# A change to a kernel

A Trainium2 kernel in raw Bass. Each change is traced through the code before it is run; then its result is given, and at the end why.

## The inputs

From the reference program:

~~~python
D_MODEL = 1024
BATCH = 1
SEQ = 512
DEPTH = 2
N_MIXERS = 2
N_A = (DEPTH + 1) // 2
N_B = DEPTH // 2
HG_EXPAND = 128
HG_HEADS = D_MODEL // 128
HG_FDIM = HG_HEADS * HG_EXPAND
HG_VDIM = D_MODEL // HG_HEADS
HG_CHUNK = 64
FOX_HEAD_DIM = 64
FOX_HEADS = D_MODEL // FOX_HEAD_DIM
FOX_BLOCK = 128
D_FF = 4 * D_MODEL
N_MOD = 6
EPS = 1e-6
kernel_name = "hybrid_hgrn2_fox_adaln_block"
_drawn_inputs = setup_inputs
def setup_inputs(seed: int = 0) -> dict:
    key = jax.random.key(seed)
    ks = jax.random.split(key, 20)
    D, F = D_MODEL, HG_FDIM
    nrm = jax.random.normal
    return {
        "x": nrm(ks[0], (BATCH, SEQ, D), jnp.float32),
        "c": nrm(ks[1], (BATCH, D), jnp.float32),
        "w_mod": nrm(ks[2], (DEPTH, D, N_MOD * D), jnp.float32) * (0.5 * D ** -0.5),
        "b_mod": nrm(ks[3], (DEPTH, N_MOD * D), jnp.float32) * 0.02,
        "norm1_w": 1.0 + 0.05 * nrm(ks[4], (DEPTH, D), jnp.float32),
        "norm2_w": 1.0 + 0.05 * nrm(ks[5], (DEPTH, D), jnp.float32),
        "hg_w_in": nrm(ks[6], (N_A, D, 2 * F + 2 * D), jnp.float32) * D ** -0.5,
        "hg_w_out": nrm(ks[7], (N_A, D, D), jnp.float32) * D ** -0.5,
        "hg_lb": 0.5 * nrm(ks[8], (DEPTH + 1, F), jnp.float32),
        "hg_gn_w": 1.0 + 0.05 * nrm(ks[9], (N_A, HG_VDIM), jnp.float32),
        "fox_w_in": nrm(ks[10], (N_B, D, 4 * D + FOX_HEADS), jnp.float32) * D ** -0.5,
        "fox_b_f": jax.random.uniform(ks[11], (N_B, FOX_HEADS), jnp.float32, 1.0, 4.0),
        "fox_qn_w": 1.0 + 0.05 * nrm(ks[12], (N_B, FOX_HEAD_DIM), jnp.float32),
        "fox_kn_w": 1.0 + 0.05 * nrm(ks[13], (N_B, FOX_HEAD_DIM), jnp.float32),
        "fox_w_out": nrm(ks[14], (N_B, D, D), jnp.float32) * D ** -0.5,
        "mlp_w1": nrm(ks[15], (DEPTH, D, D_FF), jnp.float32) * D ** -0.5,
        "mlp_w2": nrm(ks[16], (DEPTH, D_FF, D), jnp.float32) * D_FF ** -0.5,
        "final_w": 1.0 + 0.05 * nrm(ks[17], (D,), jnp.float32),
    }
def setup_inputs(seed=0):
    import zlib
    import numpy as np
    out = dict(_drawn_inputs(seed))
    spreads = {}
    factors = {'norm1_w': 3.949,
     'hg_lb': 8.0,
     'hg_gn_w': 4.854,
     'fox_qn_w': 21.494,
     'fox_kn_w': 8.0,
     'norm2_w': 4.5}
    for name, (base, spread) in spreads.items():
        noise = np.random.default_rng([zlib.crc32(name.encode()), seed]).standard_normal(out[name].shape)
        drawn = base * np.exp(spread * noise) if base else spread * noise
        out[name] = __import__('jax').numpy.asarray(drawn.astype(out[name].dtype))
    for name, factor in factors.items():
        out[name] = (out[name] * factor).astype(out[name].dtype)
    return out
~~~

## The kernel

This version passes the check below. Parts that the changes do not touch are left out, as marked.

~~~python
import numpy as np
import concourse.bass as bass
import concourse.mybir as mybir
from concourse.alu_op_type import AluOpType as ALU
from contextlib import ExitStack
F32 = mybir.dt.float32
F32R = mybir.dt.float32r
BF16 = mybir.dt.bfloat16
U8 = mybir.dt.uint8
ACT = mybir.ActivationFunctionType
AX = mybir.AxisListType
P = 128
T = 512
TT = T // P
D = 1024
KT = D // P
EPS = 1e-6
HEADS = 16
DH = 64
GROUPS = 4
GH = 2
FH = 4
GW = D // GROUPS
FF = 4 * D
HALF = FF // 2 // P
Q_IN, Q_OUT, Q_MLP = 0, 8, 10
LAYER_QUADS = 26
QUADS = 2 * LAYER_QUADS
C_N1, C_N2, C_FIN, C_LB, C_GN, C_QN, C_KN, C_BF, C_BMOD = 0, 16, 32, 40, 64, 65, 66, 67, 68
C_C = C_BMOD + 96
C_ALL = C_C + 8
SH1, SC1, G1, SH2, SC2, G2 = (8 * i for i in range(6))
MASKED = 8
SPLITS = 9
SCALES = 3
POOL_LOWS = 6
QX = P + P // 2
def build(nc, x_t, stream, mod_rows, w_forget, params, out_t):
    keep = ExitStack()
    with keep:
        def sem(name):
            return keep.enter_context(nc.semaphore(name))
        def sb(name, shape, dt, ctx=keep):
            return ctx.enter_context(nc.sbuf_tensor(name, shape, dt))
        x = sb("x", [P, KT, T], F32)
        raw = sb("raw", [P, 4, D], F32)
        whi = sb("whi", [P, 4, D], F32R)
        wlo = sb("wlo", [P, 4, D], F32R)
        par = sb("par", [P, C_ALL], F32)
        mod = sb("mod", [P, 96], F32)
        gain = sb("gain", [P, 4 * KT], F32)
        small = sb("small", [P, 64], F32)
        dots = sb("dots", [P, 4], F32)
        csil = sb("csil", [P, KT], F32)
# ... lines 55 to 58 left out
        mhalf = sb("mhalf", [P, 32], F32)
        ssq = sb("ssq", [P, 64], F32)
        rst = sb("rst", [P, 64], F32)
# ... lines 62 to 77 left out
        modf = sb("modf", [P, 2 * KT, D], F32, head0)
# ... lines 79 to 114 left out
        fscr = nc.dram_tensor("negf", [HEADS, T], F32).ap()
        banks = keep.enter_context(nc.psum_tensor("bank03", [P, 4 * T], F32))
        c_bank = banks[:, 0:2 * T]
        ps = [banks[:, T * i:T * i + T] for i in range(4)]
        ps += [keep.enter_context(nc.psum_tensor(f"bank{i}", [P, T], F32)) for i in range(4, 8)]
        raw_in = [sem(f"raw_in{i}") for i in range(4)]
        w_hi, w_lo = sem("w_hi"), sem("w_lo")
        pe_blk = sem("pe_blk")
        x_in = [sem(f"x_in{i}") for i in range(4)]
        par_in, wf_in = sem("par_in"), sem("wf_in")
        modf_in = [sem(f"modf_in{i}") for i in range(2 * KT)]
        mod_in = [sem(f"mod_in{i}") for i in range(2)]
        mod_used = sem("mod_used")
        mod_set = sem("mod_set")
        consts = sem("consts")
        masked = sem("masked")
        cact, c_bc, cb_in = sem("cact"), sem("c_bc"), sem("cb_in")
        sq0, add0, sq0_used = sem("sq0"), sem("add0"), sem("sq0_used")
        scale_mul, scale_sum = sem("scale_mul"), sem("scale_sum")
        dv = sem("dv")
        gp, q_odd = sem("gp"), sem("q_odd")
        ac = sem("ac")
        lb_mx, lb_ex = sem("lb_mx"), sem("lb_ex")
        x_sq, x_upd = sem("x_sq"), sem("x_upd")
        x_acc = sem("x_acc")
        pe_half = sem("pe_half")
        n_sum, n_var, n_rst, n_bc = (sem(n) for n in ("n_sum", "n_var", "n_rst", "n_bc"))
        h_32, x_n = sem("h_32"), sem("x_n")
        h_t, h_hi, h_lo = (sem(n) for n in ("h_t", "h_hi", "h_lo"))
        ev_q, ev_f, ev_v, ev_g = (sem(n) for n in ("ev_q", "ev_f", "ev_v", "ev_g"))
        kf = sem("kf")
        lvl, sel, qup, kup, kread = (sem(n) for n in ("lvl", "sel", "qup", "kup", "kread"))
# ... lines 147 to 150 left out
        ff_r, ff_sq, ff_hi, ff_lo = (sem(n) for n in ("ff_r", "ff_sq", "ff_hi", "ff_lo"))
        f_w, f_wl, f_pe, f_ln, f_out, f_dram = (
            sem(n) for n in ("f_w", "f_wl", "f_pe", "f_ln", "f_out", "f_dram"))
        f_bc = [sem(f"f_bc{i}") for i in range(2)]
        fx_q, fx_v, fx_g = (sem(n) for n in ("fx_q", "fx_v", "fx_g"))
        fss = sem("fss")
        f_gate = sem("f_gate")
        f_var, f_rst, f_nrm, f_tr, f_te, f_lo = (
            sem(n) for n in ("f_var", "f_rst", "f_nrm", "f_tr", "f_te", "f_lo"))
        s_pe, s_ns, s_p, s_n, s_tr, s_pt, s_pv, s_o = (
            sem(n) for n in ("s_pe", "s_ns", "s_p", "s_n", "s_tr", "s_pt", "s_pv", "s_o"))
        fy_t, fy_hi, fy_lo = (sem(n) for n in ("fy_t", "fy_hi", "fy_lo"))
        out_t_ready, out_done = sem("out_t_ready"), sem("out_done")
        TH = T // 2
        NORM0_BANKS = ps[2:4]
        OUT_UPD, MLP_UPD, LAST_UPD = 12, 8, 10
        UPD_AT = [0, 12, 20, 30, 42, 50]
        SQ_AT = {1: 0, 2: 12, 3: 22, 4: 34}
        ADD_AT = {1: 0, 2: 9, 3: 16, 4: 25}
        SUMS_BANK = {1: (0, 6), 2: (2, 3), 3: (0, 6), 4: (2, 3)}
        SPREAD_BANK = {1: (4, 5), 2: (2, 3), 3: (4, 5), 4: (2, 3)}
        def from_w_out(n):
            return n in (1, 3)
        def part(th):
            return slice(TH * th, TH * th + TH)
        def norm_at(n, th):
            return 2 * n + th
        def h_at(n, th, k):
            return KT + 2 * KT * (n - 1) + KT * th + k + 1
        def squares_at(n, th):
            return SQ_AT[n] + ((8, 12) if from_w_out(n) else (8, 10))[th]
        def adds_at(n, th):
            return ADD_AT[n] + ((6, 9) if from_w_out(n) else (6, 7))[th]
        def t_buf(th, k):
            i = (KT * th + k) % 4
            return scr[i // 2][:, part(i % 2)]
        UNITS = FH * TT
        full = [[0, 1]] + [[i] for i in range(2, 10)] + [[10, 11], [12, 13], [14, 15]]
        HALVES = [full] * (GROUPS - 1) + [[[0, 1], [2], [3]] + [[]] * 9]
        ENDS = [[[i // 2 for i in slot if i % 2] for slot in step] for step in HALVES]
        FHALVES = [[[u] for u in range(UNITS)]] * (GROUPS - 1) + [[[0], [1], [2], [], [3]] + [[]] * (UNITS - 5)]
        FENDS = [[[i // 2 for i in slot if i % 2] for slot in step] for step in FHALVES]
        TURN_ORDER = [(0, 0), (0, 1), (1, 0), (1, 1)]
        TURN_AT = {2: (0, 1, 1), 10: (1, 0, 0), 12: (1, 0, 1), 14: (1, 1, 0)}
        TURN_BANKS = [(3, 7, 6, 7)] + [(6, 4, 5, 6)] * (GROUPS - 2) + [(6, 4, 5, 5)]
        def unit(u):
            return u // (2 * TT), u // 2 % TT, u % 2
        def turns_done(s, f, w):
            return 4 * s + TURN_ORDER.index((f, w)) + 1
        def turn_of(s, u):
            if (s, u) == (0, 0):
                return 0, 1, 0
            if u not in TURN_AT:
                return None
            ahead, f, w = TURN_AT[u]
            return (s + ahead, f, w) if s + ahead < GROUPS else None
        def turn_bank(s, f, w):
            return TURN_BANKS[s][TURN_ORDER.index((f, w))]
        def dense_of(s, b):
            if s < 0:
                return "qkv"[b // 2 - 1], b % 2, (4, 6, 1)[b // 2 - 1]
            if s == GROUPS - 1:
                return "g", b % 2, 6
            return "qkgv"[b // 2], b % 2, (4, 6, 4, 6)[b // 2]
        EARLY = KT - KT // GROUPS
        HPIECES = [0, 0, 0, 3, 3, 3, 2, 2, 2, 3, 3, 3]
        FPIECES = [0, 0, 0, 2, 0, 2, 1, 2, 1, 2, 1, 2, 1, 2, 1, 2]
        V, S, G, PE = nc.vector, nc.scalar, nc.gpsimd, nc.tensor
        def tile(t, i):
            return t[:, bass.ds(i, 1), :].rearrange("p o n -> p (o n)")
        def col(t, i):
            return t[:, bass.ds(i, 1)]
        def cols(t, i):
            return t[:, P * i:P * (i + 1)]
        def level_bank(j):
            return ps[2 * j]
        def pairs_of_tiles(j, first, end):
            return level_pair(j).rearrange("p (a n) -> p a n", a=2)[:, :, 0:2 * QX].rearrange(
                "p a (b n) -> p a b n", b=2)[:, :, :, first:end]
        def level_pair(j):
            return banks[:, 2 * T * j:2 * T * j + 2 * T]
        def second_halves(t, m):
            return t.rearrange("p (b h m) -> p b h m", h=2, m=m)[:, :, 1, :]
        def ended(s, slot, ends):
            s_, slot = (s, slot - 1) if slot else (s - 1, len(ends[0]) - 1)
            return [(s_, b) for b in ends[s_][slot]] if s_ >= 0 else []
        block = keep.enter_context(nc.Block())
        @block.sync
        def _(sp):
            sp.dma_start(par[:, :], params).then_inc(par_in, 16)
            for i in range(4):
                sp.dma_start(x[:, 2 * i:2 * i + 2, :], x_t[:, 2 * i:2 * i + 2, :]).then_inc(x_in[i], 16)
            def first_rows(m):
                sp.dma_start(modf[:, m, :], mod_rows[m]).then_inc(modf_in[m], 16)
            def weight(quad, j):
                sp.dma_start(raw[:, j, :], stream[bass.ds(quad * 4 + j, 1)].rearrange("b p n -> (b p) n")
                             ).then_inc(raw_in[j], 16)
            def modulation(m, s):
                sp.wait_ge(mod_used, m - 1)
                sp.dma_start(mring[:, s, :], mod_rows[bass.ds(m + 16, 1)].rearrange("b p n -> (b p) n")
                             ).then_inc(mod_in[s], 16)
# ... lines 252 to 258 left out
            for j in range(4):
                sp.wait_ge(w_lo, j + 1)
                weight(1, j)
                if j < 2:
                    sp.dma_start(mring[:, j, :], mod_rows[16 + j]).then_inc(mod_in[j], 16)
                else:
                    modulation(j, j % 2)
            def both(first, end, ahead):
                with sp.Fori(first, end) as q:
                    for j in range(4):
                        sp.wait_ge(w_lo, (q - 1) * 4 + j + 1)
                        weight(q, j)
                        modulation((q - ahead) * 4 + j, j % 2)
            def alone(first, end):
                with sp.Fori(first, end) as q:
                    for j in range(4):
                        sp.wait_ge(w_lo, (q - 1) * 4 + j + 1)
                        weight(q, j)
# ... lines 277 to 287 left out
        def _(act):
            def hi_ahead(quad, j):
                act.wait_ge(pe_blk, quad * 4 + j + 1)
                act.wait_ge(raw_in[j], quad * 16 + 32)
                S.activation(whi[:, j, :], raw[:, j, :], ACT.Copy).then_inc(w_hi, 1)
            def upper(n, th, first, end, h, shift):
                for k in range(first, end):
                    act.wait_ge(h_t, h_at(n, th, k))
                    S.activation(h[0][:, k, part(th)], t_buf(th, k), ACT.Identity,
                                 bias=mod[:, shift + k:shift + k + 1]).then_inc(h_hi, 1)
            def upper_32(n, first, end, h, shift):
                for k in range(first, end):
                    at = KT + POOL_LOWS * (n // 2) + k + 1
                    act.wait_ge(h_t, h_at(n, 0, k))
                    S.activation(t_buf(0, k), t_buf(0, k), ACT.Identity,
                                 bias=mod[:, shift + k:shift + k + 1]).then_inc(h_32, 1)
                    act.wait_ge(h_32, at)
                    S.activation(h[0][:, k, part(0)], t_buf(0, k), ACT.Copy).then_inc(h_hi, 1)
            def square(n, upd, i, add, t, cols_, dst):
                act.wait_ge(x_upd, upd)
                act.wait_ge(x_acc, add)
                S.activation(dst[:, cols_], x[:, t, cols_], ACT.Square).then_inc(x_sq, 1)
            def square_half(n, th, t):
                r, full_ = (0, 4) if from_w_out(n) else (2, 6)
                upd = UPD_AT[r + 3 * (n > 2)] + full_ + (KT - full_) * th + t - full_ + 1
                add = ADD_AT[n] + full_ - 1 + (KT - full_ - 1) * th + t - full_
                square(n, upd, 0, add, t, part(th), sqb)
# ... lines 315 to 326 left out
            def first_hi(j):
                act.wait_ge(raw_in[j], 16)
                S.activation(whi[:, j, :], raw[:, j, :], ACT.Copy).then_inc(w_hi, 1)
            def upper_0(k):
                act.wait_ge(h_t, k + 1)
                act.wait_ge(x_n, k + 1)
                if k >= 2:
                    act.wait_ge(h_lo, k - 1)
                else:
                    act.wait_ge(n_sum, 1)
                S.activation(scr[k % 2][:, :], xn[:, k, :], ACT.Identity, scale=gain[:, k:k + 1],
                             bias=mod[:, SH1 + k:SH1 + k + 1]).then_inc(h_32, 1)
                act.wait_ge(h_32, k + 1)
                S.activation(h0[0][:, k, :], scr[k % 2][:, :], ACT.Copy).then_inc(h_hi, 1)
# ... lines 341 to 352 left out
            def odd_columns(g, j):
                act.wait_ge(qup, 18 * g + j + 1)
                S.activation(qx[:, j, :, P:QX],
                             second_halves(hq[:, j, :], 1).rearrange("p (t b) o -> p t (b o)", t=TT), ACT.Copy
                             ).then_inc(q_odd, 1)
# ... lines 358 to 477 left out
            L = LAYER_QUADS
            def forget(g):
                act.dma_start(fb[:, FH * (g % 2):FH * (g % 2) + FH, :],
                              fscr[FH * g:FH * g + FH, :].partition_broadcast(P)).then_inc(f_bc[g % 2], 16)
# ... lines 482 to 504 left out
            def fox_hi(s, b):
                n = 4 * L + 6 + 8 * s + b
                hi_ahead(n // 4, n % 4)
            def exponents(s, u):
                n, c = P * (unit(u)[1] + 1), UNITS * s + u
                act.wait_ge(s_ns, c + 1)
                if c >= 2:
                    act.wait_ge(s_tr, c - 1)
                S.activation(prob[:, u % 2, 0:n], scr[u % 2][:, 0:n], ACT.Exp, scale=-1.0,
                             bias=small[:, c:c + 1], accum_out=den[:, c:c + 1]).then_inc(s_p, 1)
            def gates(s):
                act.wait_ge(fx_g, 2 * s + 2)
                S.activation(gs[:, :, :], gs[:, :, :], ACT.Sigmoid).then_inc(f_gate, 1)
            def turned_out(s, f, w):
                act.wait_ge(f_tr, turns_done(s, f, w))
                S.activation(qk_hi[w][:, f, :], ps[turn_bank(s, f, w)][:, :], ACT.Copy,
                             scale=(qkw[:, 0:1], par[:, C_KN:C_KN + 1])[w]).then_inc(f_te, 1)
            def y_upper(s):
                for f in range(2):
                    act.wait_ge(fy_t, 2 * s + f + 1)
                    S.activation(y1[0][:, 2 * s + f, :], (acc, sqb)[f][:, :], ACT.Copy).then_inc(fy_hi, 1)
# ... lines 526 to 528 left out
            act.wait_ge(f_pe, 1)
            S.activation(gs[:, 0, :], ps[0][:, :], ACT.Abs, bias=par[:, C_BF:C_BF + 1]).then_inc(ac, 1)
            act.wait_ge(ac, 1)
            S.activation(gs[:, 0, :], gs[:, 0, :], ACT.Exp, scale=-1.0).then_inc(ac, 1)
# ... lines 533 to 570 left out
        def _(pool):
            G.memset(ident[:, :], 0.0).then_inc(gp, 1)
            G.memset(mhalf[:, :], -0.5).then_inc(gp, 1)
            G.memset(meand[:, 0:1], 1.0 / D)
            G.memset(meand[:, 1:2], 1.0 / P)
            pool.wait_ge(gp, 1)
            G.affine_select(out=ident[:, :], in_=ident[:, :], compare_op=ALU.not_equal, fill=1.0,
                            base=0, pattern=[[-1, P]], channel_multiplier=1).then_inc(gp, 1)
            pool.wait_ge(gp, 3)
            G.tensor_copy(identb[:, :], ident[:, :]).then_inc(gp, 1)
            G.memset(causal[:, :], 0.0).then_inc(gp, 1)
            pool.wait_ge(gp, 5)
            G.affine_select(out=causal[:, :], in_=causal[:, :], compare_op=ALU.is_ge, fill=-3e38,
                            base=0, pattern=[[-1, P]], channel_multiplier=1).then_inc(gp, 1)
            pool.wait_ge(gp, 6)
            G.memset(dots[:, 0:1], 0.0).then_inc(consts, 1)
            at_gp = [6]
            def mask(lv):
# ... lines 589 to 591 left out
                v = mtmp[:, :].rearrange("p (b h m) -> p b h m", h=2, m=m)
                pool.wait_ge(gp, n)
                G.memset(v[:, :, 0, :], 0.0)
                G.memset(v[:, :, 1, :], 1.0).then_inc(gp, 1)
                pool.wait_ge(gp, n + 1)
                G.affine_select(out=v[:, :, 1, :], in_=v[:, :, 1, :], compare_op=ALU.is_ge, fill=0.0,
                                base=0, pattern=[[-2 * m, nb], [0, m]], channel_multiplier=1).then_inc(gp, 1)
                pool.wait_ge(gp, n + 2)
                G.affine_select(out=v[:, :, 1, :], in_=v[:, :, 1, :], compare_op=ALU.is_gt, fill=0.0,
                                base=m, pattern=[[2 * m, nb], [0, m]], channel_multiplier=-1).then_inc(gp, 1)
                pool.wait_ge(gp, n + 3)
                G.tensor_copy(masks[:, lv, :], mtmp[:, :]).then_inc(gp, 1)
                at_gp[0] += 4
            for lv in (1, 2, 3):
                mask(lv)
            def lo(quad_plus, j):
                pool.wait_ge(w_hi, quad_plus * 4 + j + 1)
                G.tensor_tensor(wlo[:, j, :], raw[:, j, :], whi[:, j, :].bitcast(F32), ALU.subtract).then_inc(w_lo, 1)
            def root(ready, ready_at, n, done, at=0):
                pool.wait_ge(ready, ready_at)
                G.tensor_tensor(rst[:, at:at + n], ssq[:, at:at + n], mhalf[:, 0:n], ALU.pow).then_inc(done, 1)
            pool.wait_ge(n_var, 1)
            for i in (0, 2):
                ins = G.tensor_tensor(rst[:, i:i + 2], ssq[:, i:i + 2], mhalf[:, 0:2], ALU.pow)
            ins.then_inc(n_rst, 1)
            pool.wait_ge(w_lo, 1)
            for j in range(1, 4):
                lo(0, j)
            pool.wait_ge(cb_in, 2)
            for k in range(SCALES, KT):
                pool.wait_ge(modf_in[KT + k], 16)
                G.tensor_tensor(modf[:, KT + k, :], modf[:, KT + k, :], cb[:, :], ALU.mult).then_inc(scale_mul, 1)
            for lv in range(4, MASKED):
                mask(lv)
            pool.wait_ge(gp, at_gp[0])
            G.memset(mtmp[:, 0:1], 0.0).then_inc(masked, 1)
            for s in range(GROUPS):
                p0 = 2 * (s % 2)
                for slot in range(len(ENDS[s])):
                    if slot < SPLITS - 1:
                        lv, m = slot + 1, 1 << slot
                        shape = [P, T // (2 * m), m]
                        for j in range(GH):
                            kv = hk[:, p0 + j, :].rearrange("p (b h m) -> p b h m", h=2, m=m)
                            tv = hf[:, p0 + j, :].rearrange("p (b h m) -> p b h m", h=2, m=m)
                            pool.wait_ge(lvl, 18 * s + 2 * slot + j + 1)
                            last = slot == SPLITS - 2
                            G.tensor_tensor(kv[:, :, 0, :], kv[:, :, 0, :], tv[:, :, 1, 0:1].broadcast_to(shape),
                                            ALU.mult).then_inc(kup if last else kread, 1)
                            if not last:
                                pool.wait_ge(kread, 14 * s + 2 * slot + j + 1)
                                pool.wait_ge(qup, 18 * s + 2 * lv + j + 1)
                                G.tensor_tensor(tv[:, :, 0, 0], tv[:, :, 0, 0], tv[:, :, 1, 0],
                                                ALU.mult).then_inc(kup, 1)
                    if slot == SPLITS + 1:
                        root(g_var, s + 1, 4 * GH, g_rst)
            def half_root(n, th):
                root(n_var, norm_at(n, th), 2, n_rst, 2 * th)
            def lower_tokens(n, h):
                for k in range(POOL_LOWS):
                    pool.wait_ge(h_hi, h_at(n, 0, k))
                    G.tensor_tensor(h[1][:, k, part(0)], t_buf(0, k), h[0][:, k, part(0)].bitcast(F32),
                                    ALU.subtract).then_inc(h_lo, 1)
# ... lines 655 to 669 left out
        def _(pe):
            def split(quad, j):
                pe.wait_ge(w_hi, quad * 4 + j + 1)
                pe.wait_ge(w_lo, quad * 4 + j + 1)
            def product(out, w, k, hh, first, last):
                wh, wl = whi[:, w, P * k:P * k + P], wlo[:, w, P * k:P * k + P]
                PE.matmul(out, wh, hh[0], start=first, stop=False)
                PE.matmul(out, wh, hh[1], start=False, stop=False)
                return PE.matmul(out, wl, hh[0], start=False, stop=last)
            def feature_block(quad, j, bank, h, k0=0, first=True, last=True):
                split(quad, j)
                for k in range(KT):
                    mm = product(ps[bank][:, :], j, k, [h[0][:, k0 + k, :], h[1][:, k0 + k, :]],
                                 first and k == 0, last and k == KT - 1)
                mm.then_inc(pe_blk, 1)
            def half_block(quad, j, out, h, th, k0=0, first=True, last=True, between=None):
                if th == 0:
                    split(quad, j)
                for k in range(KT):
                    mm = product(out[:, part(th)], j, k, [h[0][:, k0 + k, part(th)], h[1][:, k0 + k, part(th)]],
                                 first and k == 0, last and k == KT - 1)
                    if between is not None and k in between:
                        between[k]()
                return mm
            def spread_c():
                pe.wait_ge(cact, 1)
                for k in range(KT):
                    mm = PE.transpose(cols(ps[k // 4], k % 4), csil[:, k:k + 1].broadcast_to([P, P]), ident[:, :])
                mm.then_inc(c_bc, 1)
            def norm_0():
                sums = NORM0_BANKS[0]
                for i in range(4):
                    pe.wait_ge(add0, i + 1)
                    for t in range(TT):
                        mm = PE.matmul(sums[:, t:t + 1], cols((sqb, acc)[i % 2], t), meand[:, 0:1],
                                       start=i == 0 and t == 0, stop=i == 3, skip_group_check=True)
                    mm.then_inc(sq0_used if i < 3 else n_sum, 1)
            def spread_0():
                pe.wait_ge(n_rst, 1)
                for t in range(TT):
                    mm = PE.transpose(cols(NORM0_BANKS[1], t), rst[:, t:t + 1].broadcast_to([P, P]), ident[:, :])
                mm.then_inc(n_bc, 1)
            def sums(n, th):
                bank = ps[SUMS_BANK[n][th]]
                pe.wait_ge(x_acc, adds_at(n, th))
                pe.wait_ge(x_sq, squares_at(n, th))
                for i in range(2):
                    PE.matmul(bank[:, i:i + 1], cols(acc, 2 * th + i), meand[:, 0:1], start=i == 0, stop=False,
                              skip_group_check=True)
                for i in range(2):
                    mm = PE.matmul(bank[:, i:i + 1], cols(sqb, 2 * th + i), meand[:, 0:1], start=False, stop=True,
                                   skip_group_check=True)
                mm.then_inc(n_sum, 1)
            def spread(n, th):
                bank = ps[SPREAD_BANK[n][th]]
                pe.wait_ge(n_rst, norm_at(n, th))
                if from_w_out(n) and th == 0:
                    pe.wait_ge(x_upd, UPD_AT[3 * (n > 2)] + 9)
                for i in range(2):
                    mm = PE.transpose(cols(bank, i), rst[:, 2 * th + i:2 * th + i + 1].broadcast_to([P, P]), ident[:, :])
                mm.then_inc(n_bc, 1)
            pe.wait_ge(consts, 1)
            spread_c()
            norm_0()
            spread_0()
            def half_feature(n, half, bank, h, between=None):
                if half == 0:
                    split(n // 4, n % 4)
                for k in range(4 * half, 4 * half + 4):
                    mm = product(ps[bank][:, :], n % 4, k, [h[0][:, k, :], h[1][:, k, :]], k == 0, k == KT - 1)
                    if between is not None and k == 4 * half + 1:
                        between()
                if half:
                    mm.then_inc(pe_blk, 1)
            def quarter_token(n, quarter, bank, h, between=None):
                j = n % 4
                if quarter % 2 == 0:
                    split(n // 4, j)
                for k in (2 * quarter, 2 * quarter + 1):
                    w0 = slice(GW * (k % 4), GW * (k % 4) + GW)
                    for t in range(TT):
# ... lines 751 to 765 left out
                    elif b < 4 and g:
                        pe.wait_ge(ev_v, 2 * (g - 1) + 2)
                    elif b in (4, 5) and g:
                        pe.wait_ge(ev_g, 2 * s + j + 1)
                    elif b == 6 and g:
                        pe.wait_ge(ev_q, 2 * g + 2)
                if b < 6:
                    half_feature(n, half, (6, 4, 6)[b // 2] + j, h0)
                else:
                    quarter_token(n, i - 12, 4 if g else 2, h0)
            for k in range(KT):
                pe.wait_ge(h_lo, k + 1)
                for j in range(4):
                    if k == 0:
                        split(0, j)
                    mm = product(ps[4 + j][:, :], j, k, [h0[0][:, k, :], h0[1][:, k, :]], k == 0, k == KT - 1)
                    if k == KT - 1:
                        mm.then_inc(pe_blk, 1)
            for i in range(12, 16):
                hg_half(-1, i)
            def hg_core(s, slot):
                p0 = 2 * (s % 2)
                for j in range(GH):
                    kk, qq = hk[:, p0 + j, :], hq[:, j, :]
                    if slot < SPLITS:
                        lv = slot + 1
                        if slot == 0:
                            pe.wait_ge(kf, 2 * s + j + 1)
                            pe.wait_ge(ev_q, 2 * s + j + 1)
                            pe.wait_ge(q_odd, 2 * s + j + 1)
                            if s:
# ... lines 797 to 854 left out
            def w_out_begin(quad, y, first, end):
                for i in range(first, end):
                    j, k = divmod(i, EARLY)
                    if k == 0:
                        split(quad, j)
                    product(ps[4 + j][:, :], j, k, [y[0][:, k, :], y[1][:, k, :]], k == 0, False)
            def w_out(quad, y, y_done, upd0, n):
                pe.wait_ge(*y_done)
                for j in range(4):
                    for k in range(EARLY, KT):
                        mm = product(ps[4 + j][:, :], j, k, [y[0][:, k, :], y[1][:, k, :]], False, k == KT - 1)
                    mm.then_inc(pe_blk, 1)
                for j in range(4):
                    half_block(quad + 1, j, ps[j], y, 0).then_inc(pe_half, 1)
                for j in range(4):
                    pe.wait_ge(x_upd, upd0 + j + 1)
                    between = {0: {5: lambda: sums(n, 0)}, 1: {2: lambda: spread(n, 0)}}.get(j)
                    half_block(quad + 1, j, ps[4 + j], y, 1, between=between).then_inc(pe_blk, 1)
# ... lines 873 to 930 left out
            L = LAYER_QUADS
# ... lines 932 to 988 left out
            def transposes(s, u):
                c = UNITS * s + u
                pe.wait_ge(s_n, c + 1)
                if c >= 1:
                    pe.wait_ge(s_pt, c)
                else:
                    pe.wait_ge(fx_v, 2)
                for t in range(unit(u)[1] + 1):
                    mm = PE.transpose(cols(ps[1], t), cols(prob[:, u % 2, :], t), ident[:, :])
                mm.then_inc(s_tr, 1)
# ... lines 999 to 1058 left out
                        def between():
                            turn(*turn_of(s, u))
# ... lines 1061 to 1080 left out
        def _(dve):
            chain = [0]
            def link(ins):
                chain[0] += 1
                ins.then_inc(dv, 1)
                dve.wait_ge(dv, chain[0])
            def eps_var(bank_cols, n, at=0):
                return V.tensor_scalar(ssq[:, at:at + n], bank_cols, EPS, None, ALU.add)
            def normed_0(k):
                return V.tensor_tensor(xn[:, k, :], x[:, k, :], NORM0_BANKS[1][:, :], ALU.mult)
            def lower_0(k):
                dve.wait_ge(h_hi, k + 1)
                V.tensor_tensor(h0[1][:, k, :], scr[k % 2][:, :], h0[0][:, k, :].bitcast(F32),
                                ALU.subtract).then_inc(h_lo, 1)
            def variance(n, th):
                dve.wait_ge(n_sum, norm_at(n, th))
                eps_var(ps[SUMS_BANK[n][th]][:, 0:2], 2, 2 * th).then_inc(n_var, 1)
            def scaled_tokens(n, th, first, end):
                if first == 0:
                    dve.wait_ge(n_bc, norm_at(n, th))
                for k in range(first, end):
                    if KT * th + k >= 4:
                        dve.wait_ge(h_lo, h_at(n, th, k) - 4)
                    V.scalar_tensor_tensor(out=t_buf(th, k), in0=x[:, k, part(th)],
                                           scalar=gain[:, KT * n + k:KT * n + k + 1],
                                           in1=ps[SPREAD_BANK[n][th]][:, 0:TH], op0=ALU.mult, op1=ALU.mult).then_inc(h_t, 1)
            def normed_tokens(n, th, first, end, h, shift):
                scaled_tokens(n, th, first, end)
                lower_tokens(n, th, first, end, h, shift)
            def lower_tokens(n, th, first, end, h, shift):
                for k in range(first, end):
                    dve.wait_ge(h_hi, h_at(n, th, k))
                    V.scalar_tensor_tensor(out=h[1][:, k, part(th)], in0=t_buf(th, k),
                                           scalar=mod[:, shift + k:shift + k + 1],
                                           in1=h[0][:, k, part(th)].bitcast(F32), op0=ALU.add,
                                           op1=ALU.subtract).then_inc(h_lo, 1)
            def modulation(mq, j):
                s = j % 2
                dve.wait_ge(mod_in[s], mq * 32 + 16 * (j // 2 + 1))
                if j == 0 and not (isinstance(mq, int) and mq == 0):
                    dve.wait_ge(mod_set, mq)
                V.tensor_tensor_reduce(out=mring[:, s, :], in0=mring[:, s, :], in1=cb[:, :], scale=1.0, scalar=0.0,
                                       op0=ALU.mult, op1=ALU.add, accum_out=dots[:, j:j + 1]).then_inc(mod_used, 1)
                if j == 3:
                    dve.wait_ge(mod_used, mq * 4 + 4)
                    V.tensor_copy(mod[:, bass.ds(mq * 4 + 16, 4)], dots[:, :]).then_inc(mod_set, 1)
            def lower(quad, j):
                dve.wait_ge(w_hi, quad * 4 + j + 1)
                V.tensor_tensor(wlo[:, j, :], raw[:, j, :], whi[:, j, :].bitcast(F32), ALU.subtract).then_inc(w_lo, 1)
            def lower_ahead(n):
                lower(n // 4 + 1, n % 4)
            def add_bias(lo_, hi_):
                link(V.tensor_tensor(mod[:, lo_:hi_], mod[:, lo_:hi_], par[:, C_BMOD + lo_:C_BMOD + hi_], ALU.add))
            def gains(i, norm_col, scale_col):
                link(V.scalar_tensor_tensor(out=gain[:, KT * i:KT * i + KT], in0=mod[:, scale_col:scale_col + KT],
                                            scalar=1.0, in1=par[:, norm_col:norm_col + KT],
                                            op0=ALU.add, op1=ALU.mult))
            def half_y(n, t, hi_sem, lo_sem, y):
                dve.wait_ge(hi_sem, n + 1)
                V.tensor_tensor(y[1][:, n, :], t[:, :], y[0][:, n, :].bitcast(F32), ALU.subtract).then_inc(lo_sem, 1)
# ... lines 1141 to 1144 left out
            for i in range(3):
                ins = V.tensor_tensor(lbc[:, KT * i:KT * i + KT], lb[i], small[:, 8:16], ALU.subtract)
            ins.then_inc(lb_mx, 1)
            V.tensor_scalar(qkw[:, :], par[:, C_QN:C_QN + 1], DH ** -0.5, None, ALU.mult)
            dve.wait_ge(lb_ex, 1)
# ... lines 1150 to 1155 left out
            for i in range(4):
# ... lines 1157 to 1161 left out
                dve.wait_ge(sq0, i + 1)
                V.tensor_tensor(b, b, scr[i % 2][:, :], ALU.add).then_inc(add0, 1)
            def first_gain(k, total):
                return V.tensor_scalar(gain[:, k:k + 1], total, small[:, 24 + k:25 + k], par[:, C_N1 + k:C_N1 + k + 1],
                                       ALU.add, ALU.mult)
            def row_dot(m):
                dve.wait_ge(modf_in[m], 16)
                return V.tensor_tensor_reduce(out=modf[:, m, :], in0=modf[:, m, :], in1=c_bank[:, :], scale=1.0,
                                              scalar=par[:, C_BMOD + m:C_BMOD + m + 1] if m < KT else 0.0,
                                              op0=ALU.mult, op1=ALU.add, accum_out=mod[:, m:m + 1])
            dve.wait_ge(cb_in, 2)
            link(row_dot(SC1))
            first_gain(0, mod[:, SC1:SC1 + 1])
            dve.wait_ge(n_sum, 1)
            eps_var(NORM0_BANKS[0][:, 0:TT], TT).then_inc(n_var, 1)
            lower(0, 0)
            row_dot(SH1).then_inc(h_t, 1)
            dve.wait_ge(n_bc, 1)
            normed_0(0).then_inc(x_n, 1)
            link(row_dot(SC1 + 1))
            first_gain(1, mod[:, SC1 + 1:SC1 + 2])
            lower_0(0)
            row_dot(SH1 + 1).then_inc(h_t, 1)
            normed_0(1).then_inc(x_n, 1)
            normed_0(2).then_inc(x_n, 1)
            link(row_dot(SC1 + 2))
            first_gain(2, mod[:, SC1 + 2:SC1 + 3])
            lower_0(1)
            row_dot(SH1 + 2).then_inc(h_t, 1)
            for k in range(SCALES, KT):
                row_dot(SH1 + k)
                normed_0(k).then_inc(x_n, 1)
                lower_0(k - 1)
                dve.wait_ge(scale_sum, k + 1 - SCALES)
                first_gain(k, mod[:, SC1 + k:SC1 + k + 1]).then_inc(h_t, 1)
            lower_0(KT - 1)
            def hg_dense(s, b):
                n, g, j = 6 + 8 * s + b, s + 1, b % 2
                if b in (4, 5):
                    at = 2 * (g % 2) + j
                    dve.wait_ge(ev_f, 2 * g + j + 1)
                    c = 2 * g + j
                    V.tensor_scalar(hf[:, at, :], hf[:, at, :], lbc[:, 8 + c:9 + c], lbc[:, c:c + 1],
                                    ALU.mult, ALU.add)
                    V.tensor_scalar(hk[:, at, :], hk[:, at, :], lbc[:, 8 + c:9 + c], None, ALU.mult).then_inc(kf, 1)
                    dve.wait_ge(ev_q, 2 * g + j + 1)
                    dve.wait_ge(kf, 2 * g + j + 1)
# ... lines 1209 to 1284 left out
            def update(t, bank, cols_, gate):
                V.scalar_tensor_tensor(out=x[:, t, cols_], in0=ps[bank][:, cols_], scalar=mod[:, gate + t:gate + t + 1],
                                       in1=x[:, t, cols_], op0=ALU.mult, op1=ALU.add).then_inc(x_upd, 1)
            def added(square_at, cols_):
                dve.wait_ge(x_sq, square_at)
                V.tensor_tensor(acc[:, cols_], acc[:, cols_], sqb[:, cols_], ALU.add).then_inc(x_acc, 1)
            def turnover(n, q0, gate, half0, h, shift):
                all_ = slice(0, T)
# ... lines 1293 to 1306 left out
                def second_update(t):
                    dve.wait_ge(pe_blk, 4 * q0 + per * (t + 1))
                    update(t, (4 if from_w_out(n) else 6) + t - full_, part(1), gate)
                def second_added(t):
                    if t < KT - 1:
                        added(SQ_AT[n] + KT + t - full_ + 1, part(1))
                def second(t):
                    second_update(t)
                    second_added(t)
                def low_of(t):
                    for i in range(per):
                        lower_ahead(4 * q0 + per * t + i)
# ... lines 1319 to 1358 left out
            def finished(th):
                dve.wait_ge(n_bc, norm_at(4, th))
                for k in range(KT):
                    V.scalar_tensor_tensor(out=x[:, k, part(th)], in0=x[:, k, part(th)],
                                           scalar=par[:, C_FIN + k:C_FIN + k + 1],
                                           in1=ps[SPREAD_BANK[4][th]][:, 0:TH], op0=ALU.mult, op1=ALU.mult).then_inc(out_t_ready, 1)
            def first_part(q0, gate, start_at):
                with dve.Fori(0, 4) as q:
                    for j in range(0, 4, 2):
                        n = q * 2 + j // 2
                        dve.wait_ge(pe_blk, (q + q0) * 4 + j + 2)
                        V.scalar_tensor_tensor(out=tile(x, n), in0=ps[4 + j // 2][:, :], scalar=col(mod, n + gate),
                                               in1=tile(x, n), op0=ALU.mult, op1=ALU.add).then_inc(x_upd, 1)
                        for s in range(2):
                            lower(q + (q0 + 1), j + s)
                        if start_at is not None:
                            for s in range(2):
                                modulation(q + start_at, j + s)
            def last_gains():
                dve.wait_ge(mod_set, 20)
                add_bias(48, 96)
                gains(2, C_N1 + 8, 48 + SC1)
                gains(3, C_N2 + 8, 48 + SC2)
                dve.wait_ge(f_w, 1)
                V.tensor_tensor(wfs[1][:, :], wf[:, :], wfs[0][:, :].bitcast(F32), ALU.subtract).then_inc(f_wl, 1)
# ... lines 1384 to 1407 left out
            L = LAYER_QUADS
            def sums(g, w):
                for i in range(2):
                    dve.wait_ge(fx_q, 4 * g + 2 * w + i + 1)
                    V.tensor_reduce(out=ssq[:, 16 * w + 8 * i:16 * w + 8 * i + 8],
                                    in_=(sqb, acc)[i][:, :].rearrange("p (a d) -> p a d", d=DH), axis=AX.X,
                                    op=ALU.add).then_inc(fss, 1)
                    dve.wait_ge(fss, 4 * g + 2 * w + i + 1)
                    at = slice(16 * w + 8 * i, 16 * w + 8 * i + 8)
                    V.tensor_scalar(ssq[:, at], ssq[:, at], 1.0 / DH, EPS, ALU.mult, ALU.add).then_inc(f_var, 1)
            def normed(g, w):
                for i in range(2):
                    dve.wait_ge(f_rst, 4 * g + 2 * w + i + 1)
                    v = qkt[w][:, 2 * i:2 * i + 2, :].rearrange("p t (a d) -> p (t a) d", d=DH)
                    V.tensor_tensor(v, v, rst[:, 16 * w + 8 * i:16 * w + 8 * i + 8].unsqueeze(2).broadcast_to([P, 8, DH]),
                                    ALU.mult).then_inc(f_nrm, 1)
            def scored(c):
                dve.wait_ge(s_pe, c + 1)
                if c >= 2:
                    dve.wait_ge(s_p, c - 1)
            def biased(c):
                s, u = divmod(c, UNITS)
                f, i, b = unit(u)
                n = P * (i + 1)
                if u == 0:
                    dve.wait_ge(f_bc[s % 2], 16 * (s // 2 + 1))
                scored(c)
                V.memset(dots[:, c % 4:c % 4 + 1], 0.0)
                V.tensor_tensor_reduce(out=scr[b][:, 0:n], in0=ps[3 * b][:, 0:n],
                                       in1=fb[:, FH * (s % 2) + 2 * f + b, 0:n], scale=-1.0, scalar=3e38,
                                       op0=ALU.add, op1=ALU.min, accum_out=small[:, c:c + 1]).then_inc(s_ns, 1)
            def turned(s, u):
                n, c = P * (unit(u)[1] + 1), UNITS * s + u
                dve.wait_ge(s_tr, c + 1)
                if c >= 2:
                    dve.wait_ge(s_pv, c // 2)
                V.tensor_copy(pT[:, u % 2, 0:n], ps[1][:, 0:n]).then_inc(s_pt, 1)
            def turned_low(s, f, w):
                dve.wait_ge(f_te, turns_done(s, f, w))
                V.scalar_tensor_tensor(out=qk_lo[w][:, f, :], in0=ps[turn_bank(s, f, w)][:, :],
                                       scalar=(qkw[:, 0:1], par[:, C_KN:C_KN + 1])[w],
                                       in1=qk_hi[w][:, f, :].bitcast(F32), op0=ALU.mult,
                                       op1=ALU.subtract).then_inc(f_lo, 1)
            def scaled(c):
                u = c % UNITS
                n = P * (unit(u)[1] + 1)
                over = rst[:, 32 + u:33 + u]
                dve.wait_ge(s_p, c + 1)
                link(V.reciprocal(over, den[:, c:c + 1]))
                V.tensor_scalar(prob[:, u % 2, 0:n], prob[:, u % 2, 0:n], over, None, ALU.mult).then_inc(s_n, 1)
            def half_out(s):
                dve.wait_ge(s_pv, UNITS // 2 * s + TT)
                V.tensor_copy(ot[:, :], ps[2][:, :]).then_inc(s_o, 1)
            def gated(s):
                dve.wait_ge(f_gate, s + 1)
                for f in range(2):
                    if f:
                        dve.wait_ge(s_pv, UNITS // 2 * s + 2 * TT)
                    V.tensor_tensor((acc, sqb)[f][:, :], (ot, ps[2])[f][:, :], gs[:, f, :], ALU.mult).then_inc(fy_t, 1)
            def y_lower(s):
                for f in range(2):
                    half_y(2 * s + f, (acc, sqb)[f], fy_hi, fy_lo, y1)
# ... lines 1470 to 1477 left out
            V.tensor_tensor_scan(out=gs[:, 1, :], data0=prob[:, 0, :], data1=scr[1][:, :], initial=0.0,
                                 op0=ALU.mult, op1=ALU.add).then_inc(f_out, 1)
            normed(0, 0)
            sums(0, 1)
# ... lines 1482 to 1526 left out
_INS = ("x_t", "stream", "mod_rows", "w_forget", "params")
def _laid_out(i):
    def feature_block(w, n):
        return w[:, P * n:P * n + P].reshape(KT, P, P).transpose(1, 0, 2).reshape(P, D)
    def token_blocks(w, c0):
        part = w[:, c0:c0 + GW].reshape(2, 4, P, GW).transpose(0, 2, 1, 3)
        return list(part.reshape(2, P, D))
# ... lines 1534 to 1536 left out
        def gate_blocks(g):
            w = (hg_in, fox_in)[layer]
            return [feature_block(w, 24 + 2 * g + j) for j in range(2)]
# ... lines 1540 to 1549 left out
                if g:
                    blocks += gate_blocks(g - 1)
                blocks += token_blocks(fox_in, 2 * D + GW * g)
        blocks += gate_blocks(GROUPS - 1)
        w_out = i["hg_w_out" if layer == 0 else "fox_w_out"][0]
        blocks += [feature_block(w_out, n) for n in range(KT)]
        w1, w2 = i["mlp_w1"][layer], i["mlp_w2"][layer]
        for half in range(2):
            blocks += [feature_block(w1, HALF * half + n) for n in range(HALF)]
            for n in range(KT):
                for s in range(2):
                    k0 = D * (2 * half + s)
                    blocks.append(feature_block(w2[k0:k0 + D], n))
    stream = np.stack(blocks)
    mod_rows = np.ascontiguousarray(i["w_mod"].transpose(0, 2, 1)).reshape(2 * 48, P, D)
    gate = np.zeros((D, P), np.float32)
    gate[:, 0:HEADS] = fox_in[:, 4 * D:]
    def columns(v):
        return v.reshape(-1, P).T
    bias = np.zeros((P, 1), np.float32)
    bias[0:HEADS, 0] = i["fox_b_f"][0]
    twice = [np.concatenate([i[n][0], i[n][0]])[:, None] for n in ("fox_qn_w", "fox_kn_w")]
    params = np.concatenate(
        [columns(i["norm1_w"].reshape(-1)), columns(i["norm2_w"].reshape(-1)), columns(i["final_w"]),
         columns(i["hg_lb"].reshape(-1)), i["hg_gn_w"][0][:, None], *twice, bias,
         columns(i["b_mod"].reshape(-1)), columns(i["c"].reshape(-1))], axis=1)
    x_t = np.ascontiguousarray(i["x"][0].T).reshape(KT, P, T).transpose(1, 0, 2)
    return {"x_t": x_t, "stream": stream, "mod_rows": mod_rows,
            "w_forget": feature_block(gate, 0), "params": params}
def kernel(**inputs):
    import concourse.bacc as bacc
# ... lines 1581 to 1584 left out
    for name in _INS:
        arrays[name] = np.ascontiguousarray(laid[name])
        args.append(nc.dram_tensor(name, arrays[name].shape, F32, kind="ExternalInput").ap())
    args.append(nc.dram_tensor("out_t", (P, KT, T), F32, kind="ExternalOutput").ap())
# ... lines 1589 to 1593 left out
~~~

## The check

Each version is built for the chip and then run in the instruction-level simulator with its race detector on. The run must end, and the outputs must be finite and agree with the reference within bounds. A version can fail by a data race, a semaphore race, a deadlock, NaN or inf, wrong values, a read of memory that it has not written, or a refusal by the build. The simulator fills memory that was never written with NaN and refuses most reads of bytes that still belong to an earlier tile.

## Change 1, to the kernel above

~~~diff
--- before.py
+++ after.py
@@ -33,6 +33,7 @@
 MASKED = 8
 SPLITS = 9
 SCALES = 3
+ON_PE = (KT + 1, 1)
 POOL_LOWS = 6
 QX = P + P // 2
 def build(nc, x_t, stream, mod_rows, w_forget, params, out_t):
@@ -128,7 +129,7 @@
         mod_set = sem("mod_set")
         consts = sem("consts")
         masked = sem("masked")
-        cact, c_bc, cb_in = sem("cact"), sem("c_bc"), sem("cb_in")
+        cact, c_bc, cb_in, pe_dot = sem("cact"), sem("c_bc"), sem("cb_in"), sem("pe_dot")
         sq0, add0, sq0_used = sem("sq0"), sem("add0"), sem("sq0_used")
         scale_mul, scale_sum = sem("scale_mul"), sem("scale_sum")
         dv = sem("dv")
@@ -163,6 +164,7 @@
         out_t_ready, out_done = sem("out_t_ready"), sem("out_done")
         TH = T // 2
         NORM0_BANKS = ps[2:4]
+        DOTS_AT = (ps[2][:, 8:9], ps[7][:, 0:1])
         OUT_UPD, MLP_UPD, LAST_UPD = 12, 8, 10
         UPD_AT = [0, 12, 20, 30, 42, 50]
         SQ_AT = {1: 0, 2: 12, 3: 22, 4: 34}
@@ -610,10 +612,7 @@
             def root(ready, ready_at, n, done, at=0):
                 pool.wait_ge(ready, ready_at)
                 G.tensor_tensor(rst[:, at:at + n], ssq[:, at:at + n], mhalf[:, 0:n], ALU.pow).then_inc(done, 1)
-            pool.wait_ge(n_var, 1)
-            for i in (0, 2):
-                ins = G.tensor_tensor(rst[:, i:i + 2], ssq[:, i:i + 2], mhalf[:, 0:2], ALU.pow)
-            ins.then_inc(n_rst, 1)
+            root(n_var, 1, TT, n_rst)
             pool.wait_ge(w_lo, 1)
             for j in range(1, 4):
                 lo(0, j)
@@ -709,6 +708,13 @@
                 for t in range(TT):
                     mm = PE.transpose(cols(NORM0_BANKS[1], t), rst[:, t:t + 1].broadcast_to([P, P]), ident[:, :])
                 mm.then_inc(n_bc, 1)
+            def first_dots():
+                for i, m in enumerate(ON_PE):
+                    pe.wait_ge(modf_in[m], 16)
+                    for k in range(KT):
+                        mm = PE.matmul(DOTS_AT[i], cols(modf[:, m, :], k), csil[:, k:k + 1],
+                                       start=k == 0, stop=k == KT - 1, skip_group_check=True)
+                    mm.then_inc(pe_dot, 1)
             def sums(n, th):
                 bank = ps[SUMS_BANK[n][th]]
                 pe.wait_ge(x_acc, adds_at(n, th))
@@ -732,6 +738,7 @@
             spread_c()
             norm_0()
             spread_0()
+            first_dots()
             def half_feature(n, half, bank, h, between=None):
                 if half == 0:
                     split(n // 4, n % 4)
@@ -778,6 +785,8 @@
                 for j in range(4):
                     if k == 0:
                         split(0, j)
+                    if k == 0 and j == 3:
+                        pe.wait_ge(h_t, 2)
                     mm = product(ps[4 + j][:, :], j, k, [h0[0][:, k, :], h0[1][:, k, :]], k == 0, k == KT - 1)
                     if k == KT - 1:
                         mm.then_inc(pe_blk, 1)
@@ -1177,13 +1186,14 @@
             lower(0, 0)
             row_dot(SH1).then_inc(h_t, 1)
             dve.wait_ge(n_bc, 1)
-            normed_0(0).then_inc(x_n, 1)
-            link(row_dot(SC1 + 1))
-            first_gain(1, mod[:, SC1 + 1:SC1 + 2])
+            for k in range(SCALES):
+                normed_0(k).then_inc(x_n, 1)
+            dve.wait_ge(pe_dot, 1)
+            first_gain(1, DOTS_AT[0])
             lower_0(0)
-            row_dot(SH1 + 1).then_inc(h_t, 1)
-            normed_0(1).then_inc(x_n, 1)
-            normed_0(2).then_inc(x_n, 1)
+            dve.wait_ge(pe_dot, 2)
+            V.tensor_scalar(mod[:, SH1 + 1:SH1 + 2], DOTS_AT[1], par[:, C_BMOD + SH1 + 1:C_BMOD + SH1 + 2], None,
+                            ALU.add).then_inc(h_t, 1)
             link(row_dot(SC1 + 2))
             first_gain(2, mod[:, SC1 + 2:SC1 + 3])
             lower_0(1)
@@ -1562,6 +1572,8 @@
                     blocks.append(feature_block(w2[k0:k0 + D], n))
     stream = np.stack(blocks)
     mod_rows = np.ascontiguousarray(i["w_mod"].transpose(0, 2, 1)).reshape(2 * 48, P, D)
+    for m in ON_PE:
+        mod_rows[m] = mod_rows[m].reshape(P, KT, P).transpose(2, 1, 0).reshape(P, D)
     gate = np.zeros((D, P), np.float32)
     gate[:, 0:HEADS] = fox_in[:, 4 * D:]
     def columns(v):
~~~

### Trace

1. Hunks in order.
 - `ON_PE = (KT + 1, 1)` = (9, 1).
 - New semaphore `pe_dot`.
 - `DOTS_AT`: bank 2 column 8, bank 7 column 0.
 - Pool: two 2-column `pow` ops become one `root(n_var, 1, TT, n_rst)` over `rst[:, 0:4]`.
 - PE: `first_dots` is added, using `modf` slots 9 and 1, `csil` and the two bank columns, and is called after `spread_0()`.
 - PE: a new `h_t >= 2` wait stands before bank 7's first product.
 - DVE: `normed_0(0..2)` are grouped; row dots 9 and 1 go, replaced by a gain read from bank 2 and a `tensor_scalar` from bank 7 into `mod[:, 1]`. One `link` goes.
 - Host: rows 9 and 1 of `mod_rows` are rearranged.

2. Do the indices name the rows removed? `SH1 = 0` and `SC1 = 8`, so `SC1 + 1` = 9 and `SH1 + 1` = 1. `DOTS_AT[0]` pairs with row 9 and feeds `first_gain(1, ...)`. `DOTS_AT[1]` pairs with row 1 and feeds `mod[:, 1]`. The order matches.

3. Is the new host layout what the matmul contracts? The old row block is [p, 128k+j], with p the output channel. `reshape(P, KT, P)` gives [p,k,j]; `transpose(2, 1, 0)` gives [j,k,p]; the final shape holds element (j, 128k+p). `cols(modf[:, m, :], k)` is therefore [j,p], the stationary operand, and `csil[:, k:k+1]` is [j,1]. The sum over j and k is the dot for channel p. `spread_c` places column k of `csil` at `cols(ps[k // 4], k % 4)`, position j, so feature 128k+j is indeed `csil[j,k]`. For k=0, 3 and 7 the slices are 0:128, 384:512 and 896:1024, all inside D. The right-hand side of the assignment is a transposed copy, so there is no overlap with its target.

4. Can `mod_rows` be assigned to? `ascontiguousarray` on a transposed numpy array copies and is writable. An input still held as a JAX array could give a read-only one. The conversion in `kernel` is partly left out, so this stays a small uncertainty.

5. Does anything else still expect the old layout? Remaining row dots in the shown code are 8, 0, 10, 2 and 3..7. Pool multiplies slots `KT + k` for k=3..7, which are 11..15. The ring reads rows from 16 upwards. Slots 9 and 1 have no other shown reader. `mod[:, 9]` is no longer written; the shown readers of layer 0's first scale go through `first_gain`, so none needs it.

6. Biases. The old dot 1 began from `par[:, C_BMOD + 1]`; the new `tensor_scalar` adds the same column. The old dot 9 began from 0.0, with `small[:, 25]` added in `first_gain`; that is still so. The result is the same apart from rounding.

7. Are the matmul inputs written first? `modf_in[9]` and `modf_in[1]` are each waited for at 16, the full count. `csil` is covered by `pe.wait_ge(cact, 1)` in `spread_c`, earlier on PE. Both operands are fp32, and the output is one fp32 column in PSUM, a form `norm_0` already uses.

8. Bank 2. `norm_0` accumulates columns 0..3, and `eps_var` reads them before `n_var`. PE waits for `n_rst` 1 in `spread_0`, and Pool gives it only after `n_var` 1. So the `start=True` for column 8 comes after both. Its clearing of the bank's bits hurts no open group, since the four sums are finished. k=0 overwrites and k=1..7 add. The Trainium skill's PSUM page says that `first_mm` clears bits over the whole bank but not data, which is harmless here.

9. Does DVE read bank 2 while PE writes it? `pe_dot` 1 rides on the k=7 matmul of row 9, and PE then moves to bank 7. The next shown write to bank 2 is `quarter_token(..., 4 if g else 2, h0)` for g=0, after PE has waited for `h_lo` 8. `lower_0(0)` follows the gain on DVE, so that gain is over. Closed.

10. Bank 7. `pe_dot` 2 follows its last matmul. DVE reads it in the instruction that raises `h_t` to 2. PE's k=0 trip issues j=0,1,2 into banks 4,5,6, then waits for `h_t` 2 before j=3 with `start=True`. The first `h_t` increment is `row_dot(SH1)`, the second is exactly this read, so no other increment can satisfy the threshold. The collision and the overwrite are both excluded.

11. Are the new DVE operands legal? Each `tensor_scalar` has one PSUM tensor input, with scalars in SBUF and SBUF outputs. The PSUM page allows VectorE one PSUM tensor input. Both outputs are fp32 [P,1].

12. Could there be a cycle? PE's `first_dots` needs only DMAs after `n_rst`. DVE needs `n_bc` 1, then `pe_dot` 1, then `h_hi` 1 for `lower_0(0)`. ACT's `upper_0(0)` needs `h_t` 1, `x_n` 1 and `n_sum` 1, all given. DVE then needs `pe_dot` 2, which PE reaches without any product. `h_t` 2 lets `upper_0(1)` run, and `lower_0(1)` gets `h_hi` 2. The middle trip k=2 has `x_n` 3 already, `h_t` 3 from `row_dot(SH1 + 2)`, and `h_lo` 1. For k=7, `h_t` is 8 and `x_n` 8, as before. The issue order of first rows is partly left out, but the shown waits on the SP queue are on `w_lo`, whose first four come from ACT, DVE and Pool without PE.

13. Grouped `normed_0`. Each writes its own `xn` slot k, and `n_bc` 1 covers bank 3. ACT waits for `x_n` k+1 and `h_t` k+1, so gain 1 and shift 1 precede `upper_0(1)`: both are issued no later than the instruction that raises `h_t` to 2, and the VectorE queue is strict FIFO. Each is a separate instruction on DVE, and the gain is followed by `lower_0(0)` and the add, so it is not left in the pipe.

14. The removed `link`. `chain` counts in Python, so later thresholds drop by one with the increments. No printed wait outside `link` names `dv`. The link protected `mod[:, 9]`, now replaced by `pe_dot`. `small[:, 25]` and `par` precede `link(row_dot(SC1))`, which still waits.

15. Pool root. `mhalf[:, 0:4]` lies inside 32 columns and was set under `gp`. `n_var` 1 and the single `n_rst` increment are unchanged, so `norm_at` counts hold.

16. Reuse of `modf` memory. Its scope is `head0`, and the successors' placement is partly left out. PE is a new reader of slots 9 and 1. A successor filled from a product must wait on `pe_blk` or another PE increment later than `first_dots`, and PE matmuls finish in program order. A successor gated only by DVE progress is not shown.

17. Weighing. Layout, bias, bank bits and the semaphore counts all close. The riskiest new access is the bank 7 read beside the main products, closed by `pe.wait_ge(h_t, 2)`. The residue is unseen aliasing and the host array's writability. The forecast is a pass.

Verdict before the run: it passes the check (chance of passing: 90 in 100).

### Result

The version passed the check. It also gave the right result on a Trainium2 chip.

## Why change 1 passed

A near version failed with a data race:

~~~text
PsumBankConflict: PSUM bank conflict (core 0): DVE READ(bank03) and the earlier PE WRITE(bank03) both use PSUM bank 2, partitions 0-31, and nothing orders them: the earlier instruction is PE instruction #44 and engine DVE is only synchronized with PE instructions through #36.
Prior Instruction I-2570 :  PE Matmult out=[dt.float32@bank03_set+1033:[[2048, 128], [1, 1]]] in=[dt.float32@csil_set+7:[[8, 128], [1, 1]], dt.float32@modf_set+1920:[[16384, 128], [1, 128]]] start_tensor_calc=False stop_tensor_calc=True tile_size=(128, 128) tile_position=(0, 0)  update:S[pe_dot]++1
[cut]
~~~

From that version to this one:

~~~diff
--- before.py
+++ after.py
@@ -165,5 +165,5 @@
         TH = T // 2
         NORM0_BANKS = ps[2:4]
-        DOTS_AT = ps[2][:, 8:10]
+        DOTS_AT = (ps[2][:, 8:9], ps[7][:, 0:1])
         OUT_UPD, MLP_UPD, LAST_UPD = 12, 8, 10
         UPD_AT = [0, 12, 20, 30, 42, 50]
@@ -713,6 +713,6 @@
                     pe.wait_ge(modf_in[m], 16)
                     for k in range(KT):
-                        mm = PE.matmul(DOTS_AT[:, i:i + 1], cols(modf[:, m, :], k), csil[:, k:k + 1],
-                                       start=i == 0 and k == 0, stop=k == KT - 1, skip_group_check=True)
+                        mm = PE.matmul(DOTS_AT[i], cols(modf[:, m, :], k), csil[:, k:k + 1],
+                                       start=k == 0, stop=k == KT - 1, skip_group_check=True)
                     mm.then_inc(pe_dot, 1)
             def sums(n, th):
@@ -786,4 +786,6 @@
                     if k == 0:
                         split(0, j)
+                    if k == 0 and j == 3:
+                        pe.wait_ge(h_t, 2)
                     mm = product(ps[4 + j][:, :], j, k, [h0[0][:, k, :], h0[1][:, k, :]], k == 0, k == KT - 1)
                     if k == KT - 1:
@@ -1188,8 +1190,8 @@
                 normed_0(k).then_inc(x_n, 1)
             dve.wait_ge(pe_dot, 1)
-            first_gain(1, DOTS_AT[:, 0:1])
+            first_gain(1, DOTS_AT[0])
             lower_0(0)
             dve.wait_ge(pe_dot, 2)
-            V.tensor_scalar(mod[:, SH1 + 1:SH1 + 2], DOTS_AT[:, 1:2], par[:, C_BMOD + SH1 + 1:C_BMOD + SH1 + 2], None,
+            V.tensor_scalar(mod[:, SH1 + 1:SH1 + 2], DOTS_AT[1], par[:, C_BMOD + SH1 + 1:C_BMOD + SH1 + 2], None,
                             ALU.add).then_inc(h_t, 1)
             link(row_dot(SC1 + 2))
~~~

The riskiest point is DVE reading a PSUM bank while PE still writes it. `pe_dot` 1 rides on row 9's k=7 matmul. PE then goes straight on to row 1, while DVE runs `first_gain(1, DOTS_AT[0])`. With `DOTS_AT = (ps[2][:, 8:9], ps[7][:, 0:1])` the read is in bank 2 and the row 1 writes are in bank 7.

The near version kept both dots in bank 2. Its message names a PE write at offset 1033 = 2·512 + 9, with `modf_set+1920` = 1024 + 7·128 and `csil_set+7`: row 1, k=7, PE #44. DVE was synchronized only through #36, eight matmuls earlier, which is row 9's last. The DVE reader is not named; it is likely `first_gain(1, DOTS_AT[:, 0:1])` after `pe_dot` 1.

The rule is in the message, and in the Trainium skill's PSUM page: two engines must not use one bank × quadrant at once, even at disjoint columns.

Moving the dot to bank 7 brings a new neighbour, the j=3 product. `pe.wait_ge(h_t, 2)` holds it until the `tensor_scalar` that reads `DOTS_AT[1]` has finished, since that instruction makes the second `h_t` increment. Leaving that wait out was not run. Bank 2's next printed writer comes only after `h_lo` 8.

The trace in hindsight. The forecast was right. Steps 9 and 10 decided it: PE leaves bank 2 after row 9, and `h_t` 2 guards bank 7.

Step 12 is false in saying that the first four `w_lo` "come from ACT, DVE and Pool without PE". Only DVE and Pool raise `w_lo` in the printed code. It also says that the shown waits on the SP queue are on `w_lo`, but the printed `modulation` helper on that queue waits on `mod_used` too. DVE's `lower(0, 0)` stands behind `dve.wait_ge(n_sum, 1)`, which PE's `norm_0` raises. No cycle follows, because `norm_0` precedes `first_dots`.

Steps 4 and 16 rested on left-out lines. The pass settles that the rows could be assigned, and that the reuse of `modf` caused no fault in this version. Step 14 put the write of `small[:, 25]` before `link(row_dot(SC1))`, though that write is in lines that are not printed.

To carry over. When PE computes several small results and DVE reads the first while PE goes on, check that the later writes use another PSUM bank (or another quadrant), not merely another column. Then check that the new bank's next PE write waits for DVE's read of it.
